# A change to a kernel

A Trainium2 kernel in raw Bass. Each change is traced through the code before it is run; then its result is given, and at the end why.

## The inputs

From the reference program:

~~~python
D_MODEL = 1024
BATCH = 1
SEQ = 512
DEPTH = 2
DEC_BATCH = 1
DEC_SEQ = 1024
PAST_LEN = 128
HEAD_DIM = 64
GRID_W = 64
Q_BLOCK = 128
ROT_DIM = HEAD_DIM // 4
ROPE_THETA = 500000.0
AXIAL_THETA = 10000.0
A_PATTERNS = ((128, 1), (512, 4), (2048, 16))
A_HEADS_PER_GROUP = 4
A_GROUPS = len(A_PATTERNS)
A_WIDTH = A_GROUPS * A_HEADS_PER_GROUP * HEAD_DIM
A_OUT = A_HEADS_PER_GROUP * HEAD_DIM
B_Q_HEADS = 12
B_KV_HEADS = 4
B_Q_WIDTH = B_Q_HEADS * HEAD_DIM
B_KV_WIDTH = B_KV_HEADS * HEAD_DIM
AB_IN = 3 * A_WIDTH + B_Q_WIDTH + 2 * B_KV_WIDTH
AB_OUT = A_OUT + B_Q_WIDTH
C_Q_HEADS = 16
C_KV_HEADS = 4
C_RADIUS = 128
C_Q_WIDTH = C_Q_HEADS * HEAD_DIM
C_KV_WIDTH = C_KV_HEADS * HEAD_DIM
C_IN = C_Q_WIDTH + 2 * C_KV_WIDTH
N_EXPERTS = 16
EXPERT_FF = 1024
CAPACITY_FACTOR = 2
N_EVEN = (DEPTH + 1) // 2
N_ODD = DEPTH // 2
NEG_INF = -1e30
EPS = 1e-6
kernel_name = "hybrid_dilated_axial_sink_ec_encoder"
_drawn_inputs = setup_inputs
def setup_inputs(seed: int = 0) -> dict:
    key = jax.random.key(seed)
    ks = jax.random.split(key, 20)
    f32 = jnp.float32
    def nrm(k, shape, scale):
        return jax.random.normal(k, shape, f32) * scale
    def gain(k, shape):
        return 1.0 + 0.05 * jax.random.normal(k, shape, f32)
    return {
        "x_prompt": nrm(ks[0], (BATCH, SEQ, D_MODEL), 1.0),
        "x_sample": nrm(ks[1], (DEC_BATCH, DEC_SEQ, D_MODEL), 1.0),
        "norm_mix": gain(ks[2], (DEPTH, D_MODEL)),
        "norm_ffn": gain(ks[3], (DEPTH, D_MODEL)),
        "w_in_ab": nrm(ks[4], (N_EVEN, D_MODEL, AB_IN), D_MODEL ** -0.5),
        "qn_a": gain(ks[5], (N_EVEN, A_GROUPS, HEAD_DIM)),
        "kn_a": gain(ks[6], (N_EVEN, A_GROUPS, HEAD_DIM)),
        "qn_b": gain(ks[7], (N_EVEN, HEAD_DIM)),
        "kn_b": gain(ks[8], (N_EVEN, HEAD_DIM)),
        "w_out_ab": nrm(ks[9], (N_EVEN, AB_OUT, D_MODEL), AB_OUT ** -0.5),
        "w_in_c": nrm(ks[10], (N_ODD, D_MODEL, C_IN), D_MODEL ** -0.5),
        "qn_c": gain(ks[11], (N_ODD, HEAD_DIM)),
        "kn_c": gain(ks[12], (N_ODD, HEAD_DIM)),
        "sink_c": nrm(ks[13], (N_ODD, C_Q_HEADS), 0.5),
        "w_out_c": nrm(ks[14], (N_ODD, C_Q_WIDTH, D_MODEL), C_Q_WIDTH ** -0.5),
        "w_router": nrm(ks[15], (DEPTH, D_MODEL, N_EXPERTS), D_MODEL ** -0.5),
        "w_gate": nrm(ks[16], (DEPTH, N_EXPERTS, D_MODEL, EXPERT_FF), D_MODEL ** -0.5),
        "w_up": nrm(ks[17], (DEPTH, N_EXPERTS, D_MODEL, EXPERT_FF), D_MODEL ** -0.5),
        "w_down": nrm(ks[18], (DEPTH, N_EXPERTS, EXPERT_FF, D_MODEL), EXPERT_FF ** -0.5),
    }
def setup_inputs(seed=0):
    import zlib
    import numpy as np
    out = dict(_drawn_inputs(seed))
    spreads = {}
    factors = {'norm_mix': 2.91,
     'qn_a': 5.127,
     'kn_a': 5.827,
     'qn_b': 5.88,
     'kn_b': 5.768,
     'qn_c': 5.93,
     'kn_c': 6.644,
     'sink_c': 8.0}
    for name, (base, spread) in spreads.items():
        noise = np.random.default_rng([zlib.crc32(name.encode()), seed]).standard_normal(out[name].shape)
        drawn = base * np.exp(spread * noise) if base else spread * noise
        out[name] = __import__('jax').numpy.asarray(drawn.astype(out[name].dtype))
    for name, factor in factors.items():
        out[name] = (out[name] * factor).astype(out[name].dtype)
    return out
~~~

## The kernel

This version passes the check below. Parts that the changes do not touch are left out, as marked.

~~~python
from contextlib import ExitStack
import numpy as np
import concourse.bass as bass
from concourse import mybir
F32 = mybir.dt.float32
F32R = mybir.dt.float32r
U32 = mybir.dt.uint32
ALU = mybir.AluOpType
ACT = mybir.ActivationFunctionType
AX = mybir.AxisListType
P = 128
SEQ, DEC_SEQ = 512, 1024
TOK = SEQ + DEC_SEQ
NT = TOK // P
PT = SEQ // P
D = 1024
KD = D // P
HD = 64
# ... lines 19 to 22 left out
CAP_P, CAP_S = 2 * SEQ // NE, 2 * DEC_SEQ // NE
CAP = CAP_P + CAP_S
EPS = 1e-6
SCALE = HD ** -0.5
REC = HD + 2
BLK = 4
# ... lines 29 to 31 left out
    tiles = []
# ... lines 33 to 40 left out
def rope_tables():
    part = []
    for kind in ("a1", "a4", "a16"):
        c, s = angles(positions(kind), HD // 4, 500000.0)
        part.append(np.stack([np.concatenate([c, c], -1), np.concatenate([-s, s], -1)], 2))
    part = np.stack(part).transpose(2, 0, 1, 3, 4)
# ... lines 47 to 54 stand in the diff
    q, k = np.arange(P)[:, None], np.arange(3 * P)[None] - P
    own = np.arange(P)[None]
# ... lines 57 to 59 left out
class Phase:
    def __init__(self, nc, state):
        self.nc, self.state = nc, state
        self.mem, self.sems, self.names = ExitStack(), ExitStack(), []
        state["n"] += 1
    def sb(self, name, shape, dt=F32):
        return self.mem.enter_context(self.nc.sbuf_tensor(f"{name}_{self.state['n']}", shape, dt))
    def psum(self, name, shape):
        return self.mem.enter_context(self.nc.psum_tensor(f"{name}_{self.state['n']}", shape, F32))
    def sem(self, name):
        s = self.sems.enter_context(self.nc.semaphore(f"{name}_{self.state['n']}"))
        self.names.append(s)
        return s
    def pool_dma_sem(self, name):
        return self.state["kept"].enter_context(self.nc.semaphore(f"{name}_{self.state['n']}"))
# ... lines 75 to 81 left out
        self.state["stack"], self.state["old"] = self.sems, self.names
class Chain:
    def __init__(self, eng, sem, base=0):
        self.eng, self.sem, self.base, self.n = eng, sem, base, 0
    def link(self, ins):
        ins.then_inc(self.sem, 1)
        self.n += 1
        self.eng.wait_ge(self.sem, self.base + self.n)
def wait_alone(eng, sem, value, tally):
    eng.wait_ge(sem, value)
    eng.sem_inc(tally, 1)
def spread(ap, axis, n):
    ap = ap.unsqueeze(axis)
    shape = list(ap.shape)
    shape[axis] = n
    return ap.broadcast_to(shape)
# ... lines 98 to 103 left out
    for _ in range(n):
        pe.matmul(bank, ident, ident, start=True, stop=True)
# ... lines 106 to 136 left out
def token_rows(rows, t, kind):
    g = t >= PT
# ... lines 139 to 145 stand in the diff
    def __init__(self, steps, turns, fresh, have, follows, split_out=()):
        self.have, self.follows, self.split_out = have, follows, split_out
        self.kinds = [st["kind"] for st in steps for _ in range(turns)]
        self.N, self.nq = len(self.kinds), steps[0]["nq"]
        self.total, self.dense = self.N * NT, self.kinds[0] == "b"
        self.units, self.groups = [], []
        for i, kind in enumerate(self.kinds):
# ... lines 153 to 164 left out
        self.norms = [(i, t) for i in range(self.N) if fresh[i] for t in range(NT)]
        self.norm_of = {(i, t): n for n, (i, t) in enumerate(self.norms)}
        self.events = self.dense_order() if self.dense else self.banded_order()
        self.count_batches()
    def unit(self, i, heads, new_group):
        segs = [(h, t) + keys(self.kinds[i], t) for h, t in heads]
# ... lines 171 to 191 left out
        pairs, events, started = self.nq // 2, [], bool(self.norm_of.get((0, 0)) == 0)
# ... lines 193 to 219 left out
    def dense_order(self):
# ... lines 221 to 225 left out
            tiles = [("P", i * NT + t) for t in range(PT + 2 if i == 0 else PT, NT)]
# ... lines 227 to 245 left out
        events = [("N", 0, 0), ("N", 0, 1), ("W", 0), ("W", 1), ("N", 1, 0), ("N", 1, 1), ("W", 2), ("W", 3)]
        turned, since = -1, {}
        def turn_up_to(n):
            nonlocal turned
            while turned < n:
# ... lines 251 to 262 stand in the diff
                if turned + 1 in since and since[turned + 1] >= 1:
# ... lines 264 to 277 stand in the diff
        for u, (_, _, batches, _) in enumerate(self.units):
            for k, blocks in enumerate(batches):
# ... lines 280 to 284 left out
                for s in spots:
                    last_in[s] = m
# ... lines 287 to 293 stand in the diff
                for k in range(len(self.units[e[1]][2])):
                    self.room["R", e[1], k] = len(self.rooms)
# ... lines 296 to 302 stand in the diff
    ph = Phase(nc, state)
    hTh, hTl = hT
    rt, em = roots[:, :, :, 0], roots[:, :, :, 1]
    squaring = name != "a"
    NS = len(steps)
    nq, nkv = steps[0]["nq"], steps[0]["nkv"]
    turns = steps[0]["w"].shape[0] - 1
    nh = nq + nkv
    NC = (nq + 2 * nkv) * HD
    dense, raw_out = name == "b", name == "a"
    KC = 512 if dense else 3 * P
    W = 64 if dense else 16
    S1, R1 = (2, 16) if dense else (1, 8)
    OC = REC if raw_out else HD
    N = turns * NS
    total = N * NT
    KW = KD // WQ
    pairs, single = nq // 2, nq % 2
# ... lines 321 to 327 stand in the diff
    fresh = [(order_of[i - 1] if i else None if name != "a" else 0) != order_of[i] for i in range(N)]
    have = WQ if loaded else 0
    skip = WQ if split else 0
    work = Work(steps, turns, fresh, skip, follow is not None, w_out["split"] if w_out else ())
    units, groups, events, batch0 = work.units, work.groups, work.events, work.batch0
    UT = len(units)
    wh, wl, raw, ident, ring0 = ring["high"], ring["low"], ring["raw"], ring["ident"], ring["first"]
    own = N * WQ
# ... lines 336 to 344 stand in the diff
    ss = ph.sb("ss", [P, 2, nh])
    ms = ph.sb("ms", [P, 2, nh])
# ... lines 347 to 359 stand in the diff
    rden = ph.sb("rden", [P, 4, SG])
    osb = ph.sb("osb", [P, OR, nq, OC])
    if masks is not None:
        MW = masks.shape[1]
        maskf = ph.sb("maskf", [P, MW])
# ... lines 365 to 370 left out
    psS = ph.psum("psS", [P, 2, 1024])
    psT = ph.psum("psT", [P, 2, 512])
    psP = ph.psum("psP", [P, 512])
    psO = ph.psum("psO", [P, 512])
    const_in, ident_in, gn_in = ph.sem("const_in"), ph.sem("ident_in"), ph.sem("gn_in")
    w_in = [ph.sem(f"w_in{x}") for x in range(RING)]
    x_in = [ph.sem(f"x_in{x}") for x in range(XH)]
    x_turned, x_high, x_low = ph.sem("x_turned"), ph.sem("x_high"), ph.sem("x_low")
    x_squared, rt_ready = ph.sem("x_squared"), ph.sem("rt_ready")
    w_high, w_split = ph.sem("w_high"), ph.sem("w_split")
    projected, evacuated, squared = ph.sem("projected"), ph.sem("evacuated"), ph.sem("squared")
    summed, gained, crossed = ph.sem("summed"), ph.sem("gained"), ph.sem("crossed")
    rstd_ready, normed, turned = ph.sem("rstd_ready"), ph.sem("normed"), ph.sem("turned")
    high_out, low_out = ph.sem("high_out"), ph.sem("low_out")
    scored, max_ready, exp_done = ph.sem("scored"), ph.sem("max_ready"), ph.sem("exp_done")
    p_turned, pT_dve, pT_act = ph.sem("p_turned"), ph.sem("pT_dve"), ph.sem("pT_act")
    pv_done, o_done, stored = ph.sem("pv_done"), ph.sem("o_done"), [ph.sem(f"stored{x}") for x in range(OR)]
# ... lines 388 to 393 stand in the diff
        i, t = divmod(p, NT)
        return i // turns, i % turns, t
    def cols(q):
        return follow["cols"] if q >= own else NC
    def spot_of(q):
        return (ring0 + q) % RING
    def weights(q):
        if q >= own:
# ... lines 402 to 407 stand in the diff
        return slice(p % NT * P, (p % NT + 1) * P)
    def room_of(*key):
        return psT[:, work.room[key] % 2]
    def tile_done(g):
        i, segs = units[groups[g][-1]][0:2]
        return [i * NT + s[1] for s in segs if s[0] == nq - 1] if dense else [i * NT + segs[0][1]]
    with nc.Block() as block:
        @block.sync
        def _(sp):
            halves = 2 * len(work.norms)
            def load_x(x):
                if x >= halves:
                    return
                i, t = work.norms[x // 2]
# ... lines 422 to 428 stand in the diff
                if q >= RING:
                    i, quarter = divmod(q - RING, WQ)
                    sp.wait_ge(projected, 2 * (i * NT + NT - 1) + quarter // 2 + 1)
                sp.dma_start(raw_quarter(q), weights(q)).then_inc(w_in[(q - have) % RING], 16)
            def reorder_roots():
                sp.dma_start(roots_out.rearrange("(t p) x -> p t x", p=P), roots[:, 0]).then_inc(roots_stored, 16)
                sp.wait_ge(roots_stored, 16)
                for s, st in enumerate(steps[1:], 1):
                    for first, n in ((0, SEQ), (SEQ, DEC_SEQ)):
                        stride = STRIDES[st["kind"]][first > 0]
                        rows = roots_out[first:first + n].rearrange("(u p r) x -> p r u x", p=P, r=stride)
                        at = roots[:, s, first // P:(first + n) // P].rearrange("p (r u) x -> p r u x", r=stride)
                        sp.dma_start(at, rows).then_inc(roots_in, 16)
# ... lines 442 to 448 stand in the diff
                    sp.dma_start(sinks[:, :], sink).then_inc(mask_in, 16)
            if name == "b":
                sp.dma_start(ident, identity).then_inc(ident_in, 16)
# ... lines 452 to 475 left out
            for e in events:
                if e[0] == "N" and 2 * e[1] + e[2] >= early:
                    load_x(2 * e[1] + e[2] + XH)
# ... lines 479 to 485 stand in the diff
                        sp.dma_start(steps[s]["out"](turn, t), osb[:, p % OR].rearrange("p h c -> p (h c)"))\
                          .then_inc(stored[p % OR], 16)
# ... lines 488 to 500 left out
        def _(pool):
# ... lines 502 to 513 left out
            def head_roots(p):
                b = p % 2
                s, _, t = place(p)
                wait_alone(pool, evacuated, p + 1, tally)
                if p >= 2:
                    wait_alone(pool, normed, p - 1, tally)
# ... lines 520 to 531 stand in the diff
                                              ALU.mult, ALU.add))
                pool.tensor_tensor(rstd[:, b, :], ms[:, b, :], half[:, :], ALU.pow).then_inc(rstd_ready, 1)
            first = True
            for e in events:
                if squaring and e[0] == "N" and e[2] == 1:
                    token_root(e[1])
# ... lines 538 to 543 stand in the diff
        def _(act):
            def weight_high(q):
                if q < have:
                    act.wait_ge(loaded[q], 16)
                else:
                    act.wait_ge(w_in[(q - have) % RING], 16 * ((q - have) // RING) + 16)
                for k in range(KW):
                    ins = act.mul(wh[:, spot_of(q), k, 0:cols(q)], raw_quarter(q)[:, k], gn[:, q % WQ * KW + k:q % WQ * KW + k + 1])
                ins.then_inc(w_high, 1)
            def x_square(n, h):
# ... lines 554 to 560 stand in the diff
                         room_of("N", n, h).rearrange("p (k c) -> p k c", c=P)).then_inc(x_high, 1)
            def evacuate(p):
                b, (s, _, t) = p % 2, place(p)
                if p >= 2:
                    act.wait_ge(gained, p - 1)
                if squaring:
                    act.wait_ge(rt_ready, work.norm_of[0, t] + 1)
                elif p % (NT * turns) == 0 and s:
# ... lines 569 to 575 stand in the diff
                    act.wait_ge(turned, p - 1)
                act.activation(xn[:, p % 2, 0:nh * HD], xr[:, p % 2, :], ACT.Square).then_inc(squared, 1)
            def high(p):
                ps = room_of("T", p)
                act.wait_ge(turned, p + 1)
                act.copy(qT[:, 0:2 * pairs, tile_cols(p)].rearrange("p (a b) c -> p a b c", b=2),
                         spread(ps[:, 0:pairs * P].rearrange("p (a c) -> p a c", c=P), 2, 2))
                if single:
                    act.copy(qT[0:HD, nq - 1, tile_cols(p)], ps[0:HD, pairs * P:pairs * P + P])
                act.copy(kT[:, :, 0, tile_cols(p)], ps[:, kblk:TC].rearrange("p (h c) -> p h c", c=P)).then_inc(high_out, 1)
            def exponentials(u):
                g = work.group_of[u]
                off = sum(len(units[x][1]) for x in groups[g] if x < u)
                segs = units[u][1]
                act.wait_ge(max_ready, u + 1)
# ... lines 591 to 601 stand in the diff
                ins.then_inc(exp_done, 1)
            def copy_turned(u, k):
                act.wait_ge(p_turned, batch0[u] + k + 1)
# ... lines 605 to 611 stand in the diff
                while given < n:
                    exponentials(given)
                    given += 1
            def squares():
                while to_square:
                    x_square(*to_square.pop(0))
            for e in events:
                if e[0] == "N":
# ... lines 620 to 622 left out
                    if e[1] == 0 and not dense:
                        squares()
# ... lines 625 to 639 stand in the diff
                    if e[2] == 1:
                        evacuate(e[1])
# ... lines 642 to 654 left out
        def _(dve):
# ... lines 656 to 664 left out
            def weight_low(q):
                dve.wait_ge(w_high, q - skip + 1)
                for k in range(KW):
                    ins = dve.scalar_tensor_tensor(wl[:, spot_of(q), k, 0:cols(q)], raw_quarter(q)[:, k],
# ... lines 669 to 674 left out
                dve.tensor_tensor(hTl[:, ks, tc], room_of("N", n, h).rearrange("p (k c) -> p k c", c=P),
                                  hTh[:, ks, tc].bitcast(F32), ALU.subtract).then_inc(x_low, 1)
# ... lines 677 to 683 left out
            def rotate(p):
# ... lines 685 to 694 stand in the diff
                if p >= 2:
# ... lines 696 to 704 left out
            def low(p):
# ... lines 706 to 711 left out
                dve.tensor_tensor(kT[:, :, 1, tc], ps[:, kblk:TC].rearrange("p (h c) -> p h c", c=P),
                                  kT[:, :, 0, tc].bitcast(F32), ALU.subtract).then_inc(low_out, 1)
            def maximum(u):
                g = work.group_of[u]
                i, segs = units[u][0:2]
                ns, w = len(segs), segs[0][3] * P
# ... lines 718 to 732 stand in the diff
                else:
                    h0 = i % turns * nq + segs[0][0]
                    chain.link(dve.scalar_tensor_tensor(nbias[:, r, hs], nmax[:, r, hs], -SCALE, nsink[:, h0:h0 + 2],
                                                        ALU.mult, ALU.min))
                    dve.tensor_tensor(sbias[:, r, hs], nbias[:, r, hs], sinks[:, h0:h0 + 2], ALU.add).then_inc(max_ready, 1)
            def output(g):
# ... lines 739 to 745 left out
                    dd = den2
# ... lines 747 to 756 stand in the diff
                    out = osb[:, p % OR]
                    dve.tensor_copy(out[:, :, 0:HD], o)
# ... lines 759 to 767 stand in the diff
                nonlocal stage
                while stage < x:
                    (total_of, rotate, scale)[stage](tile)
                    stage += 1
            def copies(u):
                for k in range(len(units[u][2])):
                    if not work.by_act(u, k):
                        dve.wait_ge(p_turned, batch0[u] + k + 1)
                        if work.before[u, k] >= 0:
                            dve.wait_ge(pv_done, work.before[u, k] + 1)
                        (slot, at), w = work.spot(u, k), len(units[u][2][k]) * P
                        dve.tensor_copy(pT[:, slot, at:at + w], room_of("R", u, k)[:, 0:w]).then_inc(pT_dve, 1)
# ... lines 780 to 795 stand in the diff
                    if not dense:
                        tile_up_to(3)
                if e[0] == "P" and e[2] == 1:
# ... lines 799 to 802 left out
                    if not dense:
# ... lines 804 to 813 stand in the diff
                    dve.tensor_tensor(ol[:, ks, :], ring["w_out"][:, e[1]], oh[:, ks, :].bitcast(F32), ALU.subtract)
        @block.tensor
        def _(pe):
# ... lines 817 to 822 stand in the diff
                if r >= 2:
                    kind, n, *k = work.rooms[r - 2]
                    if kind == "T":
# ... lines 826 to 831 stand in the diff
                x = 2 * n + h
# ... lines 833 to 839 stand in the diff
                if half == 0 and p:
                    pe.wait_ge(evacuated, p)
# ... lines 842 to 884 left out
            def weigh(g):
# ... lines 886 to 888 left out
                for u in groups[g]:
                    segs = units[u][1]
                    for k, blocks in enumerate(units[u][2]):
                        copied(u, k)
                        slot, at = work.spot(u, k)
                        for x, (c, j) in enumerate(blocks):
                            h, t, k0, nk, mask = segs[c]
                            kv = min(h, nkv - 1)
                            ins = pe.matmul(psO[:, (off + c) * HD:(off + c + 1) * HD],
                                            pT[:, slot, at + x * P:at + (x + 1) * P],
# ... lines 899 to 904 stand in the diff
            for e in events:
# ... lines 906 to 913 left out
                if e[0] == "S":
# ... lines 915 to 922 stand in the diff
AFF_ROWS = 112
# ... lines 924 to 931 left out
    ph = Phase(nc, state)
    aff, best, at = lists
    KW = KD // WQ
    ph.sb("room", [P, 3 * KD * D + 2 * D])
    wraw, ident, wh, wl, ob = ring["w_out"], ring["ident"], ring["out_high"], ring["out_low"], ring["out_rows"]
# ... lines 937 to 942 left out
    xb = ph.sb("xb", [P, 2, D])
# ... lines 944 to 964 left out
    const_in, w_split, high_w = ph.sem("const_in"), ph.sem("w_split"), ph.sem("high_w")
    o_in, x_in = [ph.sem("o_in0"), ph.sem("o_in1")], [ph.sem("x_in0"), ph.sem("x_in1")]
    merge_max, merge_exp, merged = ph.sem("merge_max"), ph.sem("merge_exp"), ph.sem("merged")
    turned, oh_out, ol_out = ph.sem("turned"), ph.sem("oh_out"), ph.sem("ol_out")
    multiplied, y_ready, squared = ph.sem("multiplied"), ph.sem("y_ready"), ph.sem("squared")
# ... lines 970 to 974 left out
    choice_order, tally, gained = ph.sem("choice_order"), ph.sem("tally"), ph.sem("gained")
# ... lines 976 to 983 left out
    tiles = lambda rows: rows.rearrange("(t p) d -> t p d", p=P)
# ... lines 985 to 1275 left out
        self.aff, self.best, self.at = lists
# ... lines 1277 to 1279 left out
        self.ps, self.ident, self.idx, self.gate = ps, ident, idx, gate
        self.order, self.found, self.turned = ph.sem("topk_order"), ph.sem("found"), ph.sem("topk_turned")
        self.chosen = ph.sem("chosen")
    def vector(self, dve):
        best, at, atf, aff = self.best, self.at, self.atf, self.aff
        back, backf, cols, late, n = self.back, self.backf, self.cols, self.late, AFF_ROWS
        first, second = slice(64, 64 + NE), slice(96, 96 + NE)
        chain = Chain(dve, self.order)
# ... lines 1288 to 1309 left out
        for k, rows in enumerate((self.best, self.atf, self.back, self.backf)):
# ... lines 1311 to 1316 left out
    ph = Phase(nc, state)
# ... lines 1318 to 1320 left out
    N = len(chunks)
# ... lines 1322 to 1333 left out
    cs, cp = ph.sb("cs", [P, D]), ph.sb("cp", [CAP_P, D])
# ... lines 1335 to 1350 left out
    pool_order, tally = ph.sem("pool_order"), ph.sem("tally")
# ... lines 1352 to 1620 left out
def encoder(nc, a, stop=99):
# ... lines 1622 to 1631 left out
    with ExitStack() as ctx:
        state = {"n": 0, "old": [], "stack": None, "kept": ctx}
# ... lines 1634 to 1637 left out
        ident = ctx.enter_context(nc.sbuf_tensor("ident", [P, P], F32))
# ... lines 1639 to 1658 left out
        def moe(layer, o_parts, rec, loaded, x_in, follow=()):
# ... lines 1660 to 1683 left out
        with high(1) as wh:
            with nc.sbuf_tensor("hTh1", [P, KD, TOK], F32R) as hTh, nc.sbuf_tensor("hTl1", [P, KD, TOK], F32R) as hTl:
# ... lines 1686 to 1691 left out
def lay_out(i):
# ... lines 1693 to 1706 left out
    def gains(q, k, nq, nkv=1):
        return rows(np.concatenate([q] * nq + [k] * nkv))
    part, axial = rope_tables()
    return {
# ... lines 1711 to 1715 left out
        "gain_ffn_col": np.stack([np.ascontiguousarray(x.reshape(KD, P).T) for x in i["norm_ffn"]]),
# ... lines 1717 to 1723 stand in the diff
    from concourse.bass_utils import run_bass_kernel_spmd as _run
# ... lines 1725 to 1731 left out
~~~

## The check

Each version is built for the chip and then run in the instruction-level simulator with its race detector on. The run must end, and the outputs must be finite and agree with the reference within bounds. A version can fail by a data race, a semaphore race, a deadlock, NaN or inf, wrong values, a read of memory that it has not written, or a refusal by the build. The simulator fills memory that was never written with NaN and refuses most reads of bytes that still belong to an earlier tile.

## Change 1, to the kernel above

~~~diff
--- before.py
+++ after.py
@@ -47,8 +47,9 @@
     pos = positions("b")
     cr, sr = angles(pos // 64, HD // 2, 10000.0)
     cc, sc = angles(pos % 64, HD // 2, 10000.0)
-    axial = np.stack([np.concatenate([cr, cr, cc, cc], -1), np.concatenate([-sr, sr, -sc, sc], -1)], 2)
-    return np.ascontiguousarray(part), np.ascontiguousarray(axial.transpose(1, 0, 2, 3))
+    rows = np.concatenate([cr, -sr, sr], -1).transpose(1, 0, 2)
+    within = np.concatenate([cc, -sc, sc], -1)[0][:, None]
+    return np.ascontiguousarray(part), np.ascontiguousarray(np.concatenate([rows, within], 1))
 MASKS = {"c": (0, 384), "a": (384, 384), "mod4": (768, 128), "mod2": (896, 128)}
 def mask_table():
     neg = np.float32(-1e30)
@@ -139,7 +140,7 @@
     stride, first, n, u = STRIDES[kind][g], SEQ * g, (SEQ, DEC_SEQ)[g], t - PT * g
     r, part = divmod(u, n // stride // P)
     return rows[first:first + n].rearrange("(i r) c -> r i c", r=stride)[r, part * P:(part + 1) * P]
-RING, LAG, HELD = 6, 5, 4
+RING, LAG, HELD, SLOTS = 6, 5, 4, 3
 NC_MAX = 6 * HD
 LEAST = -3.0e38
 class Work:
@@ -251,12 +252,15 @@
                 turned += 1
                 events.append(("T", turned))
         for kind, n in plan:
+            if kind == "U" and n:
+                events += [("R", n), ("V", n - 1, 1)]
+            elif kind == "U":
+                events.append(("R", n))
             if kind == "P":
                 turn_up_to(n - 2)
                 events.extend(self.projection(n, self.norm_of.get((0, n + 2)) if n < NT else None))
                 since[n] = 0
             elif kind == "U":
-                events.append(("R", n))
                 if n + 2 < len(self.units):
                     turn_up_to(self.units[n + 2][3])
                     events.append(("S", n + 2))
@@ -264,14 +268,16 @@
                     turn_up_to(turned + 1)
                 for p in since:
                     since[p] += 1
-                events.append(("V", n))
+                if n:
+                    events.append(("O", n - 1))
+                events.append(("V", n, 0))
             else:
                 if kind == "S":
                     turn_up_to(self.units[n][3])
                 events.append((kind, n))
-        return events
+        return events + [("V", len(self.units) - 1, 1), ("O", len(self.units) - 1)]
     def by_act(self, u, k):
-        return k == 0 or (self.dense and u % 2 == 1)
+        return k == 0
     def count_batches(self):
         self.batch0, self.copies, n_act, n_dve = [0], [], 0, 0
         last_in, self.before = {}, {}
@@ -287,7 +293,7 @@
             self.batch0.append(self.batch0[-1] + len(batches))
         self.rooms, self.room = [], {}
         for e in self.events:
-            if e[0] in "TN":
+            if e[0] in "TNO":
                 self.room[e] = len(self.rooms)
                 self.rooms.append(e)
             if e[0] == "R":
@@ -296,7 +302,7 @@
                     self.rooms.append(("R", e[1], k))
     def spot(self, u, k):
         if self.dense:
-            return (self.batch0[u] + k) % 2, 0
+            return (self.batch0[u] + k) % SLOTS, 0
         return u % (self.nq // 2), self.units[u][2][k][0][0] * 3 * P
 def attention_phase(nc, state, name, steps, hT, roots, x_rows, norm_gain, identity, masks, mask0, table, roots_out, sink=None,
                     ring=None, loaded=None, split=False, follow=None, w_out=None):
@@ -321,7 +327,7 @@
     kblk = (pairs + single) * P
     TC = kblk + nkv * P
     OR = 4 if dense else 2
-    XH = {"b": 4, "a": 2, "c": 3}[name]
+    XH = {"b": 3, "a": 2, "c": 3}[name]
     HC = D // 2
     SG = 2 if dense else nq
     order_of = [st["order"] for st in steps for _ in range(turns)]
@@ -336,9 +342,10 @@
     oh, ol = ring["out_high"], ring["out_low"]
     gn = ph.sb("gn", [P, KD])
     gains = ph.sb("gains", [P, NS, nh * HD])
-    rope = ph.sb("rope", [P, NS, NT, 2, W])
+    rope = ph.sb("rope", [P, NT + 1, 3 * R1] if dense else [P, NS, NT, 2, W])
     half = ph.sb("half", [P, nh])
-    xb = ph.sb("xb", [P, XH, HC])
+    if not dense:
+        xb = ph.sb("xb", [P, XH, HC])
     ssx = ph.sb("ssx", [P, 2, 2])
     mx = ph.sb("mx", [P, 2])
     xr = ph.sb("xr", [P, 2, nh * HD])
@@ -347,13 +354,23 @@
     rstd = ph.sb("rstd", [P, 2, nh])
     xg = ph.sb("xg", [P, 2, nh * HD])
     qx = ph.sb("qx", [P, 2, nh, W])
-    qc = ph.sb("qc", [P, nh, W])
+    if not dense:
+        qc = ph.sb("qc", [P, nh, W])
     xn = ph.sb("xn", [P, 2, (nq + 2 * nkv) * HD])
+    qT_at = -(-nc.sbuf_base // 32) * 32
     qT = ph.sb("qT", [P, nq, TOK], F32R)
+    if dense:
+        x_places = [nc.alloc_sbuf_tensor_at(f"xb{x}_{state['n']}", [P, HC], F32, offset=qT_at + 4 * (x * TOK + TOK - HC))
+                    for x in range(XH)]
     kT = ph.sb("kT", [P, nkv, 2, TOK], F32R)
-    V = ph.sb("V", [P, NT, nkv * HD])
+    V = ph.sb("V", [P, NT, 2 * HD], F32R) if dense else ph.sb("V", [P, NT, nkv * HD])
     prob = ph.sb("prob", [P, 2, 2 * KC])
-    pT = ph.sb("pT", [P, 2, BLK * P]) if dense else ph.sb("pT", [P, nq // 2, 2 * KC])
+    if dense:
+        pT = ph.sb("pT", [P, SLOTS, BLK, 2, P], F32R)
+        v32 = ph.sb("v32", [P, 2, HD])
+        oT = ph.sb("oT", [P, 2, 2 * P])
+    else:
+        pT = ph.sb("pT", [P, nq // 2, 2 * KC])
     nmax = ph.sb("nmax", [P, 4, SG])
     nbias = ph.sb("nbias", [P, 4, SG])
     den = ph.sb("den", [P, 4, SG])
@@ -388,6 +405,8 @@
     dve_order, pool_order, sink_ready = ph.sem("dve_order"), ph.sem("pool_order"), ph.sem("sink_ready")
     half_ready, tally = ph.sem("half_ready"), ph.sem("tally")
     out_high = ph.sem("out_high")
+    v_split, o_summed, o_turned = ph.sem("v_split"), ph.sem("o_summed"), ph.sem("o_turned")
+    o_added, rden_ready = ph.sem("o_added"), ph.sem("rden_ready")
     mask_in, roots_stored, roots_in = ph.sem("mask_in"), ph.sem("roots_stored"), ph.sem("roots_in")
     NCONST, NMASK = 1 + NS, (masks is not None) + (sink is not None)
     def place(p):
@@ -402,6 +421,10 @@
             return follow["w"].rearrange("p (q k c) -> q p k c", q=WQ, c=cols(q))[q - own]
         i = q // WQ
         return steps[i // turns]["w"][i % turns].rearrange("p (q k c) -> q p k c", q=WQ, c=NC)[q % WQ]
+    def x_half(x):
+        return x_places[x % XH][:, :] if dense else xb[:, x % XH]
+    def o_half(u, c):
+        return psO[:, c * 2 * P:c * 2 * P + 2 * P] if len(units[u][1]) > 1 else psO[:, u % 2 * 2 * P:u % 2 * 2 * P + 2 * P]
     def raw_quarter(q):
         return raw[:, spot_of(q), :, 0:cols(q)]
     def tile_cols(p):
@@ -422,7 +445,7 @@
                 if x >= XH:
                     sp.wait_ge(x_squared if squaring else x_turned, x - XH + 1)
                 rows = token_rows(x_rows, t, work.kinds[i])
-                sp.dma_start(xb[:, x % XH], rows[:, x % 2 * HC:(x % 2 + 1) * HC]).then_inc(x_in[x % XH], 16)
+                sp.dma_start(x_half(x), rows[:, x % 2 * HC:(x % 2 + 1) * HC]).then_inc(x_in[x % XH], 16)
             def load_w(q):
                 if q >= own + WQ * (follow is not None):
                     return
@@ -442,7 +465,7 @@
             def load_constants():
                 for s, st in enumerate(steps):
                     sp.dma_start(gains[:, s, :], st["gain"]).then_inc(const_in, 16)
-                sp.dma_start(rope[:, :, :, :, :], table).then_inc(const_in, 16)
+                sp.dma_start(rope[:, :, :] if dense else rope[:, :, :, :, :], table).then_inc(const_in, 16)
                 if masks is not None:
                     sp.dma_start(maskf[:, :], masks).then_inc(mask_in, 16)
                 if sink is not None:
@@ -479,7 +502,7 @@
                 if e[0] == "P" and e[1] % NT == NT - 1:
                     for quarter in (0, 1):
                         load_w(e[1] // NT * WQ + RING + 2 * e[2] + quarter)
-                if e[0] == "V":
+                if e[0] == ("O" if dense else "V"):
                     for p in tile_done(e[1]):
                         s, turn, t = place(p)
                         sp.wait_ge(o_done, e[1] + 1)
@@ -520,12 +543,19 @@
                 pool.tensor_tensor(xg[:, b, :], xr[:, b, :], gains[:, s, :], ALU.mult).then_inc(gained, 1)
                 pool.wait_ge(gained, p + 1)
                 x = xg[:, b, :].rearrange("p (h c) -> p h c", c=HD)
-                sn = rope[:, s, t, 1, :]
+                if dense:
+                    pool.tensor_tensor(V[:, t, HD:], v32[:, b, :], V[:, t, 0:HD].bitcast(F32), ALU.subtract).then_inc(v_split, 1)
                 for a in range(S1):
                     for f in range(2):
                         c0, c1 = (2 * a + f) * R1, (2 * a + 1 - f) * R1
-                        ins = pool.tensor_tensor(qx[:, b, :, c0:c0 + R1], x[:, :, c1:c1 + R1],
-                                                 spread(sn[:, c0:c0 + R1], 1, nh), ALU.mult)
+                        sn = rope[:, NT if a else t, (1 + f) * R1:(2 + f) * R1] if dense else rope[:, s, t, 1, c0:c0 + R1]
+                        ins = pool.tensor_tensor(qx[:, b, :, c0:c0 + R1], x[:, :, c1:c1 + R1], spread(sn, 1, nh), ALU.mult)
+                if dense:
+                    wait_alone(pool, squared, p + 1, tally)
+                    turned_x = xr[:, b, :].rearrange("p (h c) -> p h c", c=HD)
+                    for c0 in range(0, HD, R1):
+                        cs = rope[:, NT if c0 >= 2 * R1 else t, 0:R1]
+                        ins = pool.tensor_tensor(turned_x[:, :, c0:c0 + R1], x[:, :, c0:c0 + R1], spread(cs, 1, nh), ALU.mult)
                 ins.then_inc(crossed, 1)
                 wait_alone(pool, summed, p + 1, tally)
                 chain.link(pool.tensor_scalar(ms[:, b, :], ss[:, b, :], 1.0 / HD, em[:, steps[s]["order"], t:t + 1],
@@ -538,6 +568,8 @@
                 if e[0] == "P" and e[2] == 1:
                     if first:
                         pool.wait_ge(const_in, 16 * NCONST)
+                        if dense:
+                            chain.link(pool.tensor_scalar(gains[:, 0, 0:nq * HD], gains[:, 0, 0:nq * HD], SCALE, None, ALU.mult))
                         first = False
                     head_roots(e[1])
         @block.scalar
@@ -554,7 +586,7 @@
                 x = 2 * n + h
                 if n >= 2:
                     act.wait_ge(rt_ready, n - 1)
-                act.activation(xb[:, x % XH], xb[:, x % XH], ACT.Square, accum_out=ssx[:, n % 2, h:h + 1]).then_inc(x_squared, 1)
+                act.activation(x_half(x), x_half(x), ACT.Square, accum_out=ssx[:, n % 2, h:h + 1]).then_inc(x_squared, 1)
             def x_high_part(n, h):
                 act.wait_ge(x_turned, 2 * n + h + 1)
                 act.copy(hTh[:, h * KD // 2:(h + 1) * KD // 2, tile_cols(work.norms[n][1])],
@@ -569,7 +601,11 @@
                     act.wait_ge(roots_in, 32 * s)
                 act.wait_ge(projected, 2 * p + 2)
                 act.copy(xr[:, b, :], psP[:, 0:nh * HD])
-                act.mul(V[:, t, :], psP[:, nh * HD:NC], rt[:, steps[s]["order"], t:t + 1]).then_inc(evacuated, 1)
+                if dense:
+                    if p >= 2:
+                        act.wait_ge(v_split, p - 1)
+                    act.mul(v32[:, b, :], psP[:, nh * HD:NC], rt[:, 0, t:t + 1])
+                act.mul(V[:, t, 0:nkv * HD], psP[:, nh * HD:NC], rt[:, steps[s]["order"], t:t + 1]).then_inc(evacuated, 1)
             def square(p):
                 act.wait_ge(evacuated, p + 1)
                 if p >= 2:
@@ -591,11 +627,11 @@
                 if u >= 2:
                     act.wait_ge(p_turned, batch0[u - 1])
                 if g >= 4:
-                    act.wait_ge(o_done, g - 3)
+                    act.wait_ge(rden_ready if dense else o_done, g - 3)
                 for c, (h, t, k0, nk, mask) in enumerate(segs):
                     x = off + c
                     ins = act.activation(prob[:, u % 2, c * KC:c * KC + nk * P], psS[:, u % 2, c * 512:c * 512 + nk * P],
-                                         ACT.Exp, bias=nbias[:, g % 4, x:x + 1], scale=SCALE,
+                                         ACT.Exp, bias=nbias[:, g % 4, x:x + 1], scale=1.0 if dense else SCALE,
                                          accum_out=den[:, g % 4, x:x + 1])
                 if sink is not None and u == groups[g][-1]:
                     ins = act.activation(esink[:, g % 4, :], sbias[:, g % 4, :], ACT.Exp)
@@ -605,7 +641,18 @@
                 if work.before[u, k] >= 0:
                     act.wait_ge(pv_done, work.before[u, k] + 1)
                 (slot, at), w = work.spot(u, k), len(units[u][2][k]) * P
-                act.copy(pT[:, slot, at:at + w], room_of("R", u, k)[:, 0:w]).then_inc(pT_act, 1)
+                if dense:
+                    act.copy(pT[:, slot, :, 0, :], room_of("R", u, k).rearrange("p (x c) -> p x c", c=P)).then_inc(pT_act, 1)
+                else:
+                    act.copy(pT[:, slot, at:at + w], room_of("R", u, k)[:, 0:w]).then_inc(pT_act, 1)
+            def divide(u):
+                segs = units[u][1]
+                act.wait_ge(rden_ready, u + 1)
+                act.wait_ge(o_added, u + 1)
+                for c, (h, t, *_) in enumerate(segs):
+                    out = osb[:, (units[u][0] * NT + t) % OR, h]
+                    ins = act.mul(out, out, rden[:, u % 4, c:c + 1])
+                ins.then_inc(o_done, 1)
             scored_units, given, to_square = 0, 0, []
             def exponentials_up_to(n):
                 nonlocal given
@@ -625,15 +672,19 @@
                 if e[0] == "R":
                     exponentials_up_to(e[1] + 1)
                     for k in range(len(units[e[1]][2])):
-                        if work.by_act(e[1], k):
+                        if dense or work.by_act(e[1], k):
                             copy_turned(e[1], k)
                     exponentials_up_to(scored_units)
                 if e[0] == "S":
                     scored_units = e[1] + 1
                 if e[0] == "T":
+                    if dense:
+                        squares()
                     high(e[1])
                     if not dense:
                         exponentials_up_to(scored_units)
+                if e[0] == "O":
+                    divide(e[1])
                 if e[0] == "P":
                     exponentials_up_to(scored_units - dense)
                     squares()
@@ -685,10 +736,14 @@
                 b = p % 2
                 s, _, t = place(p)
                 x = xg[:, b, :].rearrange("p (h c) -> p h c", c=HD)
-                dve.wait_ge(gained, p + 1)
-                chain.link(dve.tensor_tensor(qc[:, :, :], x[:, :, 0:W], spread(rope[:, s, t, 0, :], 1, nh), ALU.mult))
+                if dense:
+                    part = xr[:, b, :].rearrange("p (h c) -> p h c", c=HD)
+                else:
+                    part = qc[:, :, :]
+                    dve.wait_ge(gained, p + 1)
+                    chain.link(dve.tensor_tensor(part, x[:, :, 0:W], spread(rope[:, s, t, 0, :], 1, nh), ALU.mult))
                 dve.wait_ge(crossed, p + 1)
-                chain.link(dve.tensor_tensor(x[:, :, 0:W], qc[:, :, :], qx[:, b, :, :], ALU.add))
+                chain.link(dve.tensor_tensor(x[:, :, 0:W], part, qx[:, b, :, :], ALU.add))
             def scale(p):
                 b = p % 2
                 dve.wait_ge(rstd_ready, p + 1)
@@ -718,15 +773,15 @@
                 off = sum(len(units[x][1]) for x in groups[g] if x < u)
                 r, hs = g % 4, slice(off, off + ns)
                 dve.wait_ge(scored, u + 1)
-                if masks is None:
-                    ins = dve.tensor_reduce(nmax[:, r, hs], psS[:, u % 2, :].rearrange("p (c k) -> p c k", c=ns)[:, :, 0:w],
-                                            AX.X, ALU.max)
-                else:
-                    at = segs[0][4] - mask0
-                    for c in range(ns):
-                        ps = psS[:, u % 2, c * 512:c * 512 + w]
-                        ins = dve.tensor_tensor_reduce(ps, ps, maskf[:, at:at + w], 1.0, LEAST, ALU.add, ALU.max,
-                                                       nmax[:, r, off + c:off + c + 1])
+                if dense:
+                    dve.tensor_reduce(nbias[:, r, hs], psS[:, u % 2, :].rearrange("p (c k) -> p c k", c=ns)[:, :, 0:w],
+                                      AX.X, ALU.max, negate=True).then_inc(max_ready, 1)
+                    return
+                at = segs[0][4] - mask0
+                for c in range(ns):
+                    ps = psS[:, u % 2, c * 512:c * 512 + w]
+                    ins = dve.tensor_tensor_reduce(ps, ps, maskf[:, at:at + w], 1.0, LEAST, ALU.add, ALU.max,
+                                                   nmax[:, r, off + c:off + c + 1])
                 chain.link(ins)
                 if sink is None:
                     dve.tensor_scalar(nbias[:, r, hs], nmax[:, r, hs], -SCALE, None, ALU.mult).then_inc(max_ready, 1)
@@ -747,10 +802,8 @@
                 if not raw_out:
                     chain.link(dve.reciprocal(rden[:, r, 0:ns], dd[:, r, 0:ns]))
                 p = i * NT + t
-                if h == 0:
-                    for x in range(p, p + (ns if dense else 1)):
-                        if x >= OR:
-                            dve.wait_ge(stored[x % OR], 16 * (x // OR))
+                if p >= OR:
+                    dve.wait_ge(stored[p % OR], 16 * (p // OR))
                 dve.wait_ge(pv_done, batch0[groups[g][-1] + 1])
                 o = psO[:, 0:ns * HD].rearrange("p (n c) -> p n c", c=HD)
                 if raw_out:
@@ -759,9 +812,43 @@
                     dve.tensor_copy(out[:, :, HD], nbias[:, r, :])
                     ins = dve.tensor_copy(out[:, :, HD + 1], den[:, r, :])
                 else:
-                    out = osb[:, p % OR:p % OR + ns, h] if dense else osb[:, p % OR]
+                    out = osb[:, p % OR]
                     ins = dve.tensor_tensor(out, o, spread(rden[:, r, 0:ns], 2, HD), ALU.mult)
                 ins.then_inc(o_done, 1)
+            def turned_low(u, k):
+                slot = work.spot(u, k)[0]
+                dve.wait_ge(pT_act, batch0[u] + k + 1)
+                dve.tensor_tensor(pT[:, slot, :, 1, :], room_of("R", u, k).rearrange("p (x c) -> p x c", c=P),
+                                  pT[:, slot, :, 0, :].bitcast(F32), ALU.subtract).then_inc(pT_dve, 1)
+            def join(u):
+                segs = units[u][1]
+                dve.wait_ge(pv_done, batch0[u] + 2)
+                if u >= 2:
+                    dve.wait_ge(o_turned, u - 1)
+                for c in range(len(segs)):
+                    ins = dve.tensor_reduce(oT[:, u % 2, c * P:(c + 1) * P], o_half(u, c).rearrange("p (f c) -> p c f", f=2),
+                                            AX.X, ALU.add)
+                ins.then_inc(o_summed, 1)
+            def add_halves(u):
+                i, segs = units[u][0:2]
+                ns, (h, t) = len(segs), segs[0][0:2]
+                if u >= 4:
+                    dve.wait_ge(o_done, u - 3)
+                dve.wait_ge(exp_done, u + 1)
+                dve.reciprocal(rden[:, u % 4, 0:ns], den[:, u % 4, 0:ns]).then_inc(rden_ready, 1)
+                p = i * NT + t
+                if h == 0:
+                    for x in range(p, p + ns):
+                        if x >= OR:
+                            dve.wait_ge(stored[x % OR], 16 * (x // OR))
+                dve.wait_ge(o_turned, u + 1)
+                dve.tensor_reduce(osb[:, p % OR:p % OR + ns, h],
+                                  room_of("O", u)[:, 0:ns * P].rearrange("p (n f c) -> p n c f", f=2, c=HD),
+                                  AX.X, ALU.add).then_inc(o_added, 1)
+            waiting = []
+            def maxima():
+                while waiting:
+                    maximum(waiting.pop(0))
             tile, stage = -1, 3
             split_high = [e[1] for e in events if e[0] == "OH"]
             def tile_up_to(x):
@@ -780,16 +867,25 @@
             for e in events:
                 if e[0] == "N":
                     x_low_part(e[1], e[2])
-                if e[0] == "R":
+                if e[0] == "R" and dense:
+                    turned_low(e[1], 0)
+                    if e[1]:
+                        join(e[1] - 1)
+                    turned_low(e[1], 1)
+                    tile_up_to(1)
+                elif e[0] == "R":
                     copies(e[1])
-                    if dense:
-                        tile_up_to(1)
-                if e[0] == "S":
+                if e[0] == "S" and dense and e[1] > 1:
+                    waiting.append(e[1])
+                elif e[0] == "S":
                     if e[1] == 0:
                         mask_constants()
                     maximum(e[1])
-                    if dense:
-                        tile_up_to(2)
+                if e[0] == "O":
+                    if e[1] == UT - 1:
+                        join(e[1])
+                    add_halves(e[1])
+                    tile_up_to(2)
                 if e[0] == "T":
                     tile_up_to(3 if tile == e[1] else 1)
                     low(e[1])
@@ -804,10 +900,11 @@
                         tile_up_to(1)
                 if e[0] == "W":
                     weight_low(e[1])
-                if e[0] == "V":
+                if e[0] == "V" and dense:
+                    maxima()
+                    tile_up_to(3)
+                elif e[0] == "V":
                     output(e[1])
-                    if dense:
-                        tile_up_to(3)
                 if e[0] == "OL":
                     dve.wait_ge(out_high, split_high.index(e[1]) + 1)
                     ks = slice(e[1] * KW, (e[1] + 1) * KW)
@@ -817,6 +914,9 @@
             if name == "b":
                 pe.wait_ge(ident_in, 16)
             def copied(u, k):
+                if dense:
+                    pe.wait_ge(pT_dve, batch0[u] + k + 1)
+                    return
                 pe.wait_ge(pT_act if work.by_act(u, k) else pT_dve, work.copies[batch0[u] + k])
             def room_free(key):
                 r = work.room[key]
@@ -826,6 +926,8 @@
                         pe.wait_ge(low_out, n + 1)
                     elif kind == "N":
                         pe.wait_ge(x_low, 2 * n + k[0] + 1)
+                    elif kind == "O":
+                        pe.wait_ge(o_added, n + 1)
                     else:
                         copied(n, k[0])
             def turn_x(n, h):
@@ -833,7 +935,7 @@
                 pe.wait_ge(x_in[x % XH], 16 * (x // XH) + 16)
                 room_free(("N", n, h))
                 for k in range(KD // 2):
-                    ins = pe.transpose(room_of("N", n, h)[:, k * P:(k + 1) * P], xb[:, x % XH, k * P:(k + 1) * P], ident)
+                    ins = pe.transpose(room_of("N", n, h)[:, k * P:(k + 1) * P], x_half(x)[:, k * P:(k + 1) * P], ident)
                 ins.then_inc(x_turned, 1)
             def project(p, half):
                 i, t = divmod(p, NT)
@@ -899,6 +1001,26 @@
                                             V[:, k0 + j, kv * HD:(kv + 1) * HD], start=(j == 0), stop=(j == nk - 1))
                         ins.then_inc(pv_done, 1)
                     off += len(segs)
+            def weigh_batch(u, k):
+                segs = units[u][1]
+                if k == 0:
+                    both = u > 0 and max(len(segs), len(units[u - 1][1])) > 1
+                    if u - 1 + both > 0:
+                        pe.wait_ge(o_summed, u - 1 + both)
+                    pe.wait_ge(v_split, units[u][3] + 1)
+                copied(u, k)
+                slot = work.spot(u, k)[0]
+                for x, (c, j) in enumerate(units[u][2][k]):
+                    k0, nk = segs[c][2:4]
+                    ins = pe.matmul(o_half(u, c), V[:, k0 + j, :], pT[:, slot, x, :, :].rearrange("p f c -> p (f c)"),
+                                    start=(j == 0), stop=(j == nk - 1))
+                ins.then_inc(pv_done, 1)
+            def turn_output(u):
+                pe.wait_ge(o_summed, u + 1)
+                room_free(("O", u))
+                for c in range(len(units[u][1])):
+                    ins = pe.transpose(room_of("O", u)[:, c * P:(c + 1) * P], oT[:, u % 2, c * P:(c + 1) * P], ident)
+                ins.then_inc(o_turned, 1)
             idle_bank = psS[:, 0, 0:P]
             if fresh[0]:
                 keep_busy(pe, idle_bank, ident, 3 if dense else 8)
@@ -915,8 +1037,12 @@
                     scores(e[1])
                 if e[0] == "R":
                     turn_probabilities(e[1])
-                if e[0] == "V":
+                if e[0] == "V" and dense:
+                    weigh_batch(e[1], e[2])
+                elif e[0] == "V":
                     weigh(e[1])
+                if e[0] == "O":
+                    turn_output(e[1])
             keep_busy(pe, idle_bank, ident, 9 if dense else 5)
     ph.close()
 ORDER = list(range(PT, NT)) + list(range(PT))
@@ -1717,7 +1843,7 @@
         "sink": rows(i["sink_c"][0]), "w_out_ab": i["w_out_ab"][0], "w_out_c": i["w_out_c"][0],
         "w_router": i["w_router"], "w_gate": i["w_gate"], "w_up": i["w_up"], "w_down": i["w_down"],
         "identity": np.eye(P, dtype=np.float32), "masks": mask_table(),
-        "rope_a": part, "rope_c": np.ascontiguousarray(part[:, 0:1]), "rope_axial": np.ascontiguousarray(axial[:, None]),
+        "rope_a": part, "rope_c": np.ascontiguousarray(part[:, 0:1]), "rope_axial": axial,
     }
 def kernel(**inputs):
     import concourse.bacc as _bacc
~~~

### Trace

Step 1. The diff, in order.
- `rope_tables`: the axial table becomes rows per tile plus one shared block, [P, NT+1, 48].
- `SLOTS = 3`.
- `dense_order`: `V` splits into batches 0 and 1, with batch 1 deferred; new `O` events take psT rooms.
- `by_act` becomes `k == 0`; dense `spot` uses three slots.
- `XH` for "b" goes from 4 to 3.
- SBUF: `rope` is reshaped, `xb` is overlaid on `qT`, `qc` is dropped, `V` and `pT` become F32R high/low pairs, `v32` and `oT` are new.
- Semaphores `v_split`, `o_summed`, `o_turned`, `o_added`, `rden_ready`; helpers `x_half`, `o_half`.
- SP: `x_half` loads; stores follow `O`.
- Pool: V low half, cosine products into `xr`, `SCALE` folded into q gains.
- ACT: `v32`, `divide`, `squares()` before `high` in `T`.
- DVE: negated maximum, `turned_low`, `join`, `add_halves`, deferred maxima.
- PE: `weigh_batch`, `turn_output`.

Step 2. Sizes for "b". The 12 query and 4 KV heads give 4 turns, nq=3, nkv=1, nh=4, NC=320. The table holds 13 blocks of 3*16=48, matching `rope` [P, NT+1, 48]. Cosine is at 0:16, -sin at 16:32, sin at 32:48. `sn` takes `(1+f)*R1`, so f=0 gives -sin and f=1 gives +sin. The layouts agree.

Step 3. x overlay. `x_places[x]` starts at `4 * (x*1536 + 1024)` past `qT_at` and is 2048 bytes long: head x, tokens 1024..1535, x=0..2. That fits the three heads. Could `high(8)` overwrite a live half? The earliest T(8) expected is at P(10), where `turn_up_to(n - 2)` takes `turned` from 7 to 8. P(9) carries norm 11, and `squares()` runs first. Two U events between P(8) and P(9) would move T(8) earlier; the lines placing them are left out.

Step 4. The loads with XH=3. The opening event list is fixed: `("N", 0, 0), ("N", 0, 1), ("W", 0), ("W", 1), ("N", 1, 0), ("N", 1, 1), ("W", 2), ("W", 3)`. That is four halves, x=0,1,2,3, before any P or T. Under XH=4 all four had a place of their own. Now x=3 maps to place 0.

SP runs `if x >= XH: sp.wait_ge(x_squared if squaring else x_turned, x - XH + 1)`. For "b" `squaring` is true, so half 3 waits for `x_squared` >= 1. For x=0,1,2 there is no wait.

Step 5. Who raises `x_squared`? Only `x_square`, called from `squares()`, which drains `to_square`. Calls printed on ACT:
- in the N branch, under `if e[1] == 0 and not dense:`, skipped for "b";
- in T, under the new `if dense:`;
- in P, after `exponentials_up_to(scored_units - dense)`.

ACT by hand: N(0,0) waits `x_turned` >= 1 and copies; N(0,1) waits 2; W(0), W(1) scale weights; N(1,0) waits 3; N(1,1) runs `x_high_part(1,1)`, which waits `x_turned` >= 2*1+1+1 = 4. `x_squared` is still 0, because the first P follows.

Step 6. Can `x_turned` reach 4? PE's `turn_x(1,1)` has x=3 and runs `pe.wait_ge(x_in[x % XH], 16 * (x // XH) + 16)`, that is `x_in[0]` >= 32. Half 0 gave 16, and the other 16 comes from the load of half 3. SP holds that load until `x_squared` >= 1. So SP waits for ACT, ACT for PE and PE for SP.

Step 7. Does an unseen line break the cycle? Three lines at 620-622 sit between `if e[0] == "N":` and the `not dense` guard. They must hold the call of `x_high_part` and the fill of `to_square`, and a square call there would make the guard below pointless. Lines 642-654 hold the W branch and are also left out; the P and T branches that call `squares()` are printed. "c", already at XH=3, squares at n=0 through the guard, while "b" with four places had no need. The diff adds squares only to T, and T(0) follows P(0). The `early` count moves the issue of loads but not the wait inside `load_x`.

Step 8. Is the phase always in this state? `fresh[0]` compares None with an order for name "b", so it is true and norms 0..11 are taken. Nothing makes half 3 optional.

Step 9. New output arithmetic. The stationary operand `V[:, k0 + j, :]` is [128,128] and the moving one [128,256]. psO gets high and low V on partitions 0..63 and 64..127, with high and low P in the two column halves. `join` sums the column halves into `oT`; the transpose gives [128 tokens, 128], and `add_halves` sums f=2. The value is the full product. Two segments take 512 columns, exactly one bank. Both segments are groups in one bank, and the Trainium skill's PSUM page says a second opening flag clears a first open group's bits. Blocks of segment 0 fill batch 0 (j=0..3) and segment 1 batch 1 if batches are cut in segment order, so the groups would not be open together; the cut is not printed.

Step 10. A one-segment unit uses half u%2 of the bank. Unit u+1 opens with batch 0 only after `V(u,1)` in the event order R(u+1), V(u,1), ..., V(u+1,0). The groups are sequential. PE writes half (u+1)%2 while DVE's `join(u)` may read the other half of the same bank and partitions. For one-segment units `both` is false, so the wait is only `o_summed` >= u for unit u+1, which does not cover `join(u)`. The same PSUM page makes a TensorE write against a VectorE read in one bank and quadrant a collision even at disjoint columns. Whether the race detector flags disjoint columns is not shown. This overlap comes later than the first norms.

Step 11. Scaling and division. Pool multiplies q gains by `SCALE` once, after `const_in`, and links it. Exp then uses scale 1.0 and the negated maximum, which is consistent. `divide` waits `rden_ready` and `o_added`, both u+1; SP stores after `o_done`. `v32[:, b]` is reused after `v_split` >= p-1. These close.

Step 12. Deferred maxima: S(2) is queued in U(0) and run at V(0,0). ACT wants maximum 2 only during R(1), later in DVE order. No second cycle appears there.

Step 13. Weighing. The three-way wait of steps 4 to 6 stands on printed lines, holds on every schedule and comes before the first projection of "b". The psO bank overlap is possible but later and depends on timing. The remaining doubt is a square call in the left-out ACT lines. The forecast is that the run stops with SP, ACT and PE waiting on one another.

Verdict before the run: it deadlocks (chance of passing: 10 in 100).

### Result

The version failed with a data race.

~~~text
RaceCondition: Single-core race (core 0)
WRITE(qT_1) without proper synchronization with prior op WRITE(xb2_1_56) which is Activation instruction #126, but this WRITE is only synchronized with Activation instructions through #123.
Prior Instruction I-1664 : ACT Activation wait:S[rt_ready_1]>=10 out=[dt.float32@xb2_1_56_set:[[512, 128], [1, 512]], dt.float32@ssx_1_set+3:[[4, 128], [1, 1]]] in=[dt.float32@xb2_1_56_set:[[512, 128], [1, 512]], 0, 1, 0] func=ActivationFunctionType.Square  update:S[x_squared_1]++1
Current Instruction I-1667 : ACT TensorCopy out=[dt.float32r@qT_1_set+4096:[[4608, 64], [1, 128]]] in=[dt.float32@psT_1_set+128:[[1024, 64], [1, 128]]] 
~~~

## Trying a fix

The message names two Activation instructions. The prior one, #126, squares `xb2_1_56` in place: its wait `rt_ready_1` >= 10 gives n = 11 and ssx offset 3 gives h = 1, so it is half 23, place 2. The current one writes qT_1 at offset 4096 = 2*1536 + 1024 on 64 partitions: the single-head copy of `high(8)`. `x_places` put that half at exactly those bytes. Calling `squares()` before `high` orders the issue, not the completion; `high` waits only for `turned`, which leaves ACT synchronised through #123. A repair can make ACT wait, before its first write to tokens 1024 and up, for all 2*NT = 24 squares. Tile 8 is the first such tile, and one wait there serves all three heads and the later tiles. Moving the places would undo the overlay.

~~~diff
--- before.py
+++ after.py
@@ -613,4 +613,6 @@
                 act.activation(xn[:, p % 2, 0:nh * HD], xr[:, p % 2, :], ACT.Square).then_inc(squared, 1)
             def high(p):
+                if dense and p == (TOK - HC) // P:
+                    act.wait_ge(x_squared, 2 * NT)
                 ps = room_of("T", p)
                 act.wait_ge(turned, p + 1)
~~~

The wait for 24 on `x_squared` covers the completion of every in-place square before either query copy of tile 8, and DVE's later writes follow through `high_out`. It can only deadlock if half 23 were squared after T(8), but the message places #126 before the copy. No space is added. The remaining risk is what lies behind this point: the PSUM halves of step 10, the new probability slots and the final values have not all been reached. Chance of passing: 73 in 100.

The patched version passed the check.

The run confirms that this wait clears the race and that no second fault stood behind it; the patched version was not run on a chip. It cures the fault by ordering tile 8's copies after the last square. "Moving the places would undo the overlay" is too strong: places elsewhere inside `qT` would still be an overlay. That DVE follows "through `high_out`" guesses at left-out lines. No other place needs mending.

## Why change 1 failed

The message shows the checker's rule: ACT program order does not order two ACT writes of the same bytes; a wait or an explicit drain must. Before the change `xb` had bytes of its own, so no copy into `qT` could meet a square.

Whether a chip is harmed is open: the ScalarE queue is strict FIFO, yet back-to-back ACTIVATEs overlap by about 93 ns, and both versions ran only in the simulator.

The trace in hindsight. Step 3 reached the place and closed it with "`squares()` runs first", taking ACT program order for completion. The kernel itself orders ACT after ACT by semaphore: `square` opens with `act.wait_ge(evacuated, p + 1)` on ACT's own increment. `squares()` next to `high(8)`, with the overlay offset, showed the race.

Step 4 is true, and so are the waits that step 6 quotes. The count of `x_squared` still at 0 in step 5, the cycle of step 6, and steps 7 and 13 are false: the message shows half 23 being squared, so half 3 had been loaded and some left-out ACT line squares before the first P. Step 7 turned an absence of visible `squares()` calls into a certainty and held a guard to be proof.

Step 10's overlap, repeated in step 13 and carried into the forecast of the try, is false too. With one-segment units `weigh_batch` for u+1 itself waits only `o_summed` >= u, but the event list puts `("O", n - 1)` before `("V", n, 0)`. PE therefore runs `turn_output(u)` first, and its `pe.wait_ge(o_summed, u + 1)` holds PE until `join(u)` has completed.

To carry over. When a buffer is overlaid on another, even one that the same ScalarE queue writes, look for a wait before the first overlapping write that covers the old user's completion, directly or through another engine's wait. On ScalarE, coming earlier in program order does not satisfy the checker.
